# A change to a kernel

A Trainium2 kernel in Tile. Each change is traced through the code before it is run; then its result is given, and at the end why.

## The inputs

From the reference program:

~~~python
D_MODEL = 1024
BATCH = 1
SEQ = 256
DEPTH = 4
N_MIXERS = 3
N_MLA_LAYERS = (DEPTH + 2) // 3
N_SWA_LAYERS = (DEPTH + 1) // 3
N_FOX_LAYERS = DEPTH // 3
BLOCK = 128
NEG_INF = -1e30
RMS_EPS = 1e-6
LN_EPS = 1e-5
DEEPNORM_ALPHA = (2 * DEPTH) ** 0.25
DEEPNORM_BETA = (8 * DEPTH) ** -0.25
MLA_HEADS = 16
MLA_NOPE_DIM = 64
MLA_ROPE_DIM = 32
MLA_V_DIM = 64
MLA_Q_RANK = 384
MLA_KV_RANK = 256
ROPE_THETA = 10000.0
MLA_WIDTH = MLA_HEADS * MLA_V_DIM
MLA_IN = MLA_Q_RANK + MLA_KV_RANK + MLA_ROPE_DIM + MLA_WIDTH
SWA_Q_HEADS = 16
SWA_KV_HEADS = 4
SWA_GROUP = SWA_Q_HEADS // SWA_KV_HEADS
SWA_HEAD_DIM = 64
WINDOW = 128
SWA_WIDTH = SWA_Q_HEADS * SWA_HEAD_DIM
SWA_KV_WIDTH = SWA_KV_HEADS * SWA_HEAD_DIM
SWA_IN = 2 * SWA_WIDTH + 2 * SWA_KV_WIDTH
FOX_HEADS = 16
FOX_HEAD_DIM = 64
FOX_WIDTH = FOX_HEADS * FOX_HEAD_DIM
FOX_IN = 4 * FOX_WIDTH + FOX_HEADS
DEPTH_2 = 1
POOL_WINDOWS = (2, 4, 8, 16)
POOL_GROUPS = len(POOL_WINDOWS)
POOL_WIDTH = D_MODEL // 2
EPS = 1e-6
def setup_inputs(seed=0):
    out = dict(first_inputs(seed))
    for name, value in second_inputs(seed + 1).items():
        if name != "x":
            out[name + "_2"] = value
    return out
def setup_inputs(seed=0):
    import zlib
    import numpy as np
    out = dict(_drawn_inputs(seed))
    spreads = {}
    factors = {'mla_q_norm': 8.0,
     'mla_kv_norm': 8.0,
     'swa_sinks': 8.0,
     'b_ada_2': 4.449,
     'norm_mix_g_2': 8.0,
     'pool_scale_2': 3.227,
     'norm_ffn_g_2': 23.878,
     'norm_final_g_2': 7.813}
    for name, (base, spread) in spreads.items():
        noise = np.random.default_rng([zlib.crc32(name.encode()), seed]).standard_normal(out[name].shape)
        drawn = base * np.exp(spread * noise) if base else spread * noise
        out[name] = jnp.asarray(drawn.astype(out[name].dtype))
    for name, factor in factors.items():
        out[name] = (out[name] * factor).astype(out[name].dtype)
    return out
~~~

## The kernel

This version passes the check below. Parts that the changes do not touch are left out, as marked.

~~~python
from contextlib import ExitStack
import concourse.bass as bass
from concourse import mybir
F32 = mybir.dt.float32
F32R = mybir.dt.float32r
F16 = mybir.dt.float16
I32 = mybir.dt.int32
U32 = mybir.dt.uint32
AF = mybir.ActivationFunctionType
OP = mybir.AluOpType
AX = mybir.AxisListType
PSUM = bass.MemoryType.PSUM
D = 1024
# ... lines 14 to 16 left out
LOWEST = -3.0e38
CAND = [(a, 16 // (a + 1)) for a in range(16)]
NCAND = sum(n for _, n in CAND)
# ... lines 20 to 30 left out
class Stream:
    def __init__(self, tc, units, raws, his, los, narrow, lag=2):
# ... lines 33 to 35 left out
        self.raw, self.hi, self.lo = {}, {}, {}
# ... lines 37 to 45 left out
    def _dma(self):
        u = self.d
        ap, n = self.units[u]
        self.raw[u] = self._ring(self.raws, u).new(u)
        self.nc.sync.dma_start(self.raw[u][:, :n], ap)
        self.d += 1
    def _split_hi(self):
# ... lines 53 to 55 left out
        self.nc.scalar.copy(self.hi[u][:, :n], self.raw[u][:, :n])
        self.h += 1
    def _split_lo(self):
# ... lines 59 to 61 left out
        with self.tc.issue_after(self.hold) if self.hold else ExitStack():
            self.last = self.nc.vector.tensor_sub(self.lo[u][:, :n], self.raw[u][:, :n], self.hi[u][:, :n].bitcast(F32)).ins
        del self.raw[u]
        self.l += 1
    def pump(self, most=2):
        n = len(self.units)
        ready = self.h
        for _ in range(most):
# ... lines 70 to 86 left out
    def done(self, n=1):
        for _ in range(n):
# ... lines 89 to 92 left out
def build(ctx, tc, I, out, nu1, dbg=None):
    nc = tc.nc
    V, A, G, T, SY = nc.vector, nc.scalar, nc.gpsimd, nc.tensor, nc.sync
    dbg = dbg or {}
    pers = ctx.enter_context(tc.tile_pool(name="pers", bufs=1, side="left"))
    ringp = ctx.enter_context(tc.tile_pool(name="ringp", bufs=1, side="left"))
    sm = ctx.enter_context(tc.tile_pool(name="sm", bufs=4, side="left"))
    xts = ExitStack()
    xtp = xts.enter_context(tc.tile_pool(name="xtp", bufs=1, side="left"))
    xh = xtp.tile([128, 8, 256], F32R, name="xh")
    xl = xtp.tile([128, 8, 256], F32R, name="xl")
    def const(pool, name, shape=None, eng=None):
        src = I[name]
        t = pool.tile(list(shape or src.shape), src.dtype, name=name, tag=name)
        (eng or SY).dma_start(t, src)
        return t
    def bcast(pool, row, n, name, eng=None, bufs=None):
        t = pool.tile([128, n], F32, name=name, tag=name, bufs=bufs)
        (eng or SY).dma_start(t, row.to_broadcast([128, n]))
# ... lines 112 to 118 stand in the diff
    one = ExitStack()
    R1, H1 = 1, 4
    RP, HP = 3, 4
    NU1 = len(nu1) - 16
    ringq = one.enter_context(tc.tile_pool(name="ringq", bufs=1, side="right"))
    acts = one.enter_context(tc.tile_pool(name="acts", bufs=1, side="right"))
    first = ExitStack()
    fst = first.enter_context(tc.tile_pool(name="fst", bufs=1, side="right"))
    pacc = one.enter_context(tc.tile_pool(name="pacc", bufs=4, space=PSUM))
    ps_ = one.enter_context(tc.tile_pool(name="ps", bufs=2, space=PSUM))
    pt_ = one.enter_context(tc.tile_pool(name="pt", bufs=1, space=PSUM))
    po_ = one.enter_context(tc.tile_pool(name="po", bufs=1, space=PSUM))
    units = [(I["wall"][u, :, :n], n) for u, n in enumerate(nu1)]
    units += [(I["uT"][e], 1024) for e in range(128)] + [(I["v"][e], 1024) for e in range(128)]
    st = Stream(tc, units, [Ring(ringp, "raw", RP, F32), Ring(ringq, "rawq", R1, F32)],
                [Ring(ringp, "hi", HP, F32R), Ring(ringq, "hiq", H1, F32R)],
                [Ring(ringp, "lo", HP, F32R), Ring(ringq, "loq", H1, F32R)], NU1)
    def acc(name="acc"):
        return pacc.tile([128, 512], F32, name=name, tag="acc")
    mhalf = pers.tile([128, 2], F32, name="mhalf")
    G.memset(mhalf, -0.5)
    def rsqrt(v, n):
        y = sm.tile([128, n], F32, name="rs", tag=f"rs{n}")
        G.tensor_tensor(y, v, mhalf[:, 0:n], op=OP.pow)
        return y
    def split(src, hi, lo):
        A.copy(hi, src)
        V.tensor_sub(lo, src, hi.bitcast(F32))
    def transposed(src, i, affine=None):
        for g in range(2):
            p = ps_.tile([128, 512], F32, name="tp", tag="s")
            for k in range(4):
                T.transpose(p[:, k * 128:(k + 1) * 128], src[:, (4 * g + k) * 128:(4 * g + k + 1) * 128], ident)
# ... lines 152 to 154 left out
            if affine is None:
                split(pv, hi, lo)
            else:
                f = acts.tile([128, 4, 128], F32, name="aff", tag="P", bufs=2)
                for k in range(4):
                    sc, sh = (affine[c][:, 4 * g + k:4 * g + k + 1] for c in range(2))
                    if k < 2:
                        A.activation(f[:, k, :], pv[:, k, :], AF.Identity, scale=sc, bias=sh)
                    else:
                        V.tensor_scalar(f[:, k, :], pv[:, k, :], sc, sh, op0=OP.mult, op1=OP.add)
                split(f, hi, lo)
    def wst(p, w, kt=8, xs=None, off=0):
# ... lines 167 to 169 left out
        for wp, xp in ((h, xs[0]), (h, xs[1]), (l, xs[0])):
            for k in range(kt):
                T.matmul(p, wp[:, off + k * 128:off + (k + 1) * 128], xp[:, k, :], start=(n == 0), stop=(n == 3 * kt - 1))
                n += 1
    def xst(p, w, i, k0, kn, ncol, first, last, xs=None, off=0):
# ... lines 175 to 177 left out
        for xp, wp in ((xs[0], h), (xs[1], h), (xs[0], l)):
            for k in range(kn):
                T.matmul(p, xp[:, k0 + k, i * 128:(i + 1) * 128], wp[:, off + k * ncol:off + (k + 1) * ncol],
                         start=(first and n == 0), stop=(last and n == 3 * kn - 1))
                n += 1
    def xst_all(p, ws, i, spans, ncol):
        todo = [(c, u, k) for cs in ((0, 1), (2,)) for u, (k0, kn) in enumerate(spans) for c in cs for k in range(kn)]
        for m, (c, u, k) in enumerate(todo):
            x, w = (xl if c == 1 else xh), ws[u][c // 2]
            T.matmul(p, x[:, spans[u][0] + k, i * 128:(i + 1) * 128], w[:, k * ncol:(k + 1) * ncol], start=(m == 0), stop=(m == len(todo) - 1))
    cb = bcast(fst, I["c"], D, "cb")
    modT = pers.tile([128, 48], F32, name="modT")
    badaT = const(fst, "badaT")
    mod_n = [0]
    mod_t = {}
    def mod_load():
        n = len(mod_t)
        if n < 48:
            t = fst.tile([128, D], F32, name="wada", tag="wada", bufs=1)
            SY.dma_start(t, I["wadaT"][n])
            mod_t[n] = t
    def mod_step(k=1):
        for _ in range(k):
# ... lines 201 to 203 left out
            with tc.issue_after(st.last):
                V.tensor_tensor_reduce(mod_t[n], mod_t[n], cb, 1.0, 0.0, op0=OP.mult, op1=OP.add, accum_out=modT[:, n:n + 1])
            mod_n[0] += 1
            mod_load()
            if mod_n[0] == 48:
                V.tensor_add(modT, modT, badaT)
    def ln_front(i, y, gb, bb):
        z = acts.tile([128, D], F32, name="z", tag="z", bufs=2)
        st_ = sm.tile([128, 2, 6], F32, name="bn", tag="bn")
        for n in range(2):
            V.scalar_tensor_tensor(z[:, n * 512:(n + 1) * 512], xr[:, i, n * 512:(n + 1) * 512], ALPHA, y[n], op0=OP.mult, op1=OP.add)
            V.bn_stats(st_[:, n, :], z[:, n * 512:(n + 1) * 512])
        mv = sm.tile([128, 2], F32, name="mv", tag="mv")
        V.bn_aggr(mv, st_)
        v = sm.tile([128, 1], F32, name="ve", tag="ve")
        V.tensor_scalar_add(v, mv[:, 1:2], LN_EPS)
        rs = rsqrt(v, 1)
        for n in range(2):
            s = slice(n * 512, (n + 1) * 512)
            V.scalar_tensor_tensor(z[:, s], z[:, s], mv[:, 0:1], gb[:, s], op0=OP.subtract, op1=OP.mult)
            st.hold = V.scalar_tensor_tensor(xr[:, i, s], z[:, s], rs, bb[:, s], op0=OP.mult, op1=OP.add).ins
    cmask = const(acts, "cmask")
    class Attn:
        def __init__(self, npairs, v, vcol, sg, bias=None, fox=None, sink=None, half=0.5, rows=False, og=None):
            self.np, self.v, self.vcol, self.sg = npairs, v, vcol, sg
            self.bias, self.fox, self.sink, self.half, self.rows = bias, fox, sink, half, rows
            self.qk, self.P, self.PT = {}, {}, {}
            self.og = og or (ogh, ogl)
        def S(self, p):
# ... lines 233 to 252 stand in the diff
            if self.fox is not None:
                cq = self.fox[2][:, :, 2 * p:2 * p + 2]
                V.tensor_add(m, m, cq)
                V.tensor_sub(nm, cq, m)
            elif self.sink is not None:
                V.tensor_max(m, m, self.sink[:, p])
                V.tensor_scalar_mul(nm, m, -1.0)
            else:
                V.tensor_scalar_mul(nm, m, -1.0)
            for h in range(2):
                for t, (c0, kn) in enumerate(((0, 128), (128, 256))):
                    A.activation(P[:, h, c0:c0 + kn], P[:, h, c0:c0 + kn], AF.Exp, bias=nm[:, t, h:h + 1], accum_out=den[:, t, h:h + 1])
            if self.sink is not None:
                e = sm.tile([128, 2, 2], F32, name="es", tag="es")
                V.tensor_add(e, nm, self.sink[:, p])
                A.activation(e, e, AF.Exp)
                V.tensor_add(den, den, e)
            self.P[p] = (P, den)
        def norm(self, p):
            P, den = self.P[p]
            r = sm.tile([128, 2, 2], F32, name="rd", tag="rd")
            V.reciprocal(r, den)
            for h in range(2):
                for t, (c0, kn) in enumerate(((0, 128), (128, 256))):
                    V.tensor_scalar(P[:, h, c0:c0 + kn], P[:, h, c0:c0 + kn], r[:, t, h:h + 1], self.half, op0=OP.mult, op1=OP.mult)
        def Tr(self, p, h):
            P = self.P[p][0]
            if h == 0:
                self.PT[p] = acts.tile([128, 2, 384], F32, name="PT", tag="PT", bufs=2)
            t = pt_.tile([128, 512], F32, name="pt", tag="pt")
            for b in range(3):
                T.transpose(t[:, b * 128:(b + 1) * 128], P[:, h, b * 128:(b + 1) * 128], ident)
            A.copy(self.PT[p][:, h, :], t[:, 0:384])
            if h == 1:
                self.P.pop(p)
        def PV(self, p):
            PT = self.PT.pop(p)
            o = po_.tile([128, 256], F32, name="o", tag="o")
            for h in range(2):
                r = slice(h * 64, h * 64 + 64)
                c = self.vcol(p, h)
                T.matmul(o[r, 0:256], self.v[:, 0, c:c + 64], PT[:, h, 0:256], start=True, stop=False)
                T.matmul(o[r, 128:256], self.v[:, 1, c:c + 64], PT[:, h, 256:384], start=False, stop=True)
            if self.sg is not None:
                f = acts.tile([128, 256], F32, name="of", tag="of", bufs=2)
# ... lines 298 to 303 left out
    def gate_unit(sg, n):
        p = acc("gp")[:, 0:256]
        wst(p, st.take())
        st.done()
        th = acts.tile([128, 256], F32, name="th", tag="th", bufs=2)
        A.activation(th, p, AF.Tanh, scale=0.5)
        V.scalar_tensor_tensor(sg[:, n, :], th, 1.0, p, op0=OP.add, op1=OP.mult)
    def out_proj(at, drain, gb, bb, nxt_T):
# ... lines 312 to 319 left out
        y0 = [acc("y0a"), acc("y0b")]
        drain(op0)
        y1 = [acc("y1a"), acc("y1b")]
# ... lines 323 to 332 left out
    def run_layer(at, npairs, proj, gates, gb, bb, nxt_T, mods):
        gi = 0
        for p in range(npairs):
# ... lines 336 to 345 left out
            for _ in range(gates[p]):
# ... lines 347 to 368 left out
    def ln_bc(l):
        return (bcast(fst, I["ln_g"][l:l + 1], D, "lng"), bcast(fst, I["ln_b"][l:l + 1], D, "lnb"))
    sg = fst.tile([128, 8, 256], F32, name="sg")
    vt = fst.tile([128, 2, D], F32, name="vt")
    QK = tuple((2 * u, 2) for u in range(4))
    def layer_pool(name):
        es = ExitStack()
        return es, es.enter_context(tc.tile_pool(name=name, bufs=1, side="right"))
    def T_next(i):
        transposed(xr[:, i, :], i)
    def mla(j, l, tile1_T, nxt_T):
        gb, bb = ln_bc(l)
        es, lp = layer_pool(f"mla{j}")
        qn = const(lp, "mla_qn")
        kvn = const(lp, "mla_kvn")
        qtab = const(lp, "mla_qtab")
        ktab = const(lp, "mla_ktab")
        ws = [st.take() for _ in range(6)]
# ... lines 387 to 390 left out
        for i in range(2):
            pa = [acc("ha"), acc("hb")]
# ... lines 393 to 398 left out
            ss = sm.tile([128, 3], F32, name="ss", tag="ss")
            jk = acts.tile([128, 336], F32, name="jk", tag="PT", bufs=2)
            A.activation(jk, pa[0][:, 0:336], AF.Square, accum_out=ss[:, 0:1])
            A.activation(jk[:, 0:48], pa[1][:, 0:48], AF.Square, accum_out=ss[:, 1:2])
            A.activation(jk[:, 0:256], pa[1][:, 48:304], AF.Square, accum_out=ss[:, 2:3])
            v2 = sm.tile([128, 2], F32, name="v2", tag="v2")
            V.tensor_add(v2[:, 0:1], ss[:, 0:1], ss[:, 1:2])
            V.tensor_scalar(v2[:, 0:1], v2[:, 0:1], 1.0 / 384, RMS_EPS, op0=OP.mult, op1=OP.add)
            V.tensor_scalar(v2[:, 1:2], ss[:, 2:3], 1.0 / 256, RMS_EPS, op0=OP.mult, op1=OP.add)
            rs = rsqrt(v2, 2)
            cn = acts.tile([128, 768], F32, name="cn", tag="z", bufs=2)
# ... lines 410 to 414 left out
            kr = lp.tile([128, 32], F32, name="kr", tag="kr")
            V.tensor_mul(kr, pa[1][:, 304:336], ktab[:, i, 0, :])
            V.tensor_mul(rt[:, 0, 0:16], k2, ktab[:, i, 1, 0:16])
            V.tensor_mul(rt[:, 0, 16:32], k1, ktab[:, i, 1, 16:32])
            V.tensor_add(kr, kr, rt[:, 0, :])
            V.tensor_copy(cn[:, 640:768].rearrange("p (a b) -> p a b", a=4), kr[:, None, :].to_broadcast([128, 4, 32]))
# ... lines 421 to 423 left out
        def c_T(i, cn):
            for g, (b0, b1) in enumerate(((0, 4), (4, 6))):
                p = acc("cp")
                for b in range(b0, b1):
                    T.transpose(p[:, (b - b0) * 128:(b - b0 + 1) * 128], cn[:, b * 128:(b + 1) * 128], ident)
                for b in range(b0, b1):
                    pv = p[:, (b - b0) * 128:(b - b0 + 1) * 128]
                    if b == 5:
                        A.copy(kR[:, i * 128:(i + 1) * 128], pv)
# ... lines 433 to 435 left out
                    A.activation(hi, pv, AF.Copy, scale=sc)
                    V.scalar_tensor_tensor(lo, pv, sc, hi.bitcast(F32), op0=OP.mult, op1=OP.subtract)
# ... lines 438 to 444 left out
        for kt in kts:
            G.tensor_copy(kt[64:128, 0, :], kR[64:128, :])
            G.tensor_copy(kt[0:64, 1, :], kR[0:64, :])
        cq, ck = (ch[:, 0:3, :], cl[:, 0:3, :]), (ch[:, 3:5, :], cl[:, 3:5, :])
        for n in range(2):
            w = st.take()
            for i in range(2):
                p = acc("vp")
                xst(p, w, i, 0, 2, 512, True, True, xs=ck)
                A.copy(vt[:, i, n * 512:(n + 1) * 512], p)
            st.done()
        kw = [None]
        def proj(p, part):
            if part == 0:
# ... lines 459 to 461 left out
                pk = acc("kp")[:, 0:256]
# ... lines 463 to 465 left out
                A.copy(kt[0:64, 0, :], pk[0:64, :])
                V.tensor_copy(kt[64:128, 1, :], pk[64:128, :])
                w = proj.w = st.take()
                q = proj.q = acts.tile([128, 2, 256], F32, name="q", tag="q", bufs=2)
# ... lines 470 to 472 left out
            pq = acc("qp")[:, 0:256]
# ... lines 474 to 485 left out
        at = Attn(8, vt, lambda p, h: p * 128 + h * 64, sg, rows=True)
# ... lines 487 to 489 left out
    def pair_proj(at, units, ks=None, kreuse=None):
        def proj(p, part):
            if part == 0 and kreuse is None:
                pk = acc("kp")[:, 0:256]
                wst(pk, st.take())
                st.done()
                proj.k = acts.tile([128, 256], F32, name="k", tag="k", bufs=3)
                A.copy(proj.k, pk)
            if part == 1:
                pq = acc("qp")[:, 0:256]
                wst(pq, st.take())
                st.done()
                q = acts.tile([128, 256], F32, name="qq", tag="q", bufs=2)
                A.mul(q, pq, 0.125)
                at.qk[p] = (q, proj.k if kreuse is None else kreuse(p))
# ... lines 505 to 509 left out
    def swa(l, tile1_T, nxt_T):
        gb, bb = ln_bc(l)
        es, lp = layer_pool("swa")
        sink = bcast(lp, I["sink"], 32, "sink")
        sinkv = sink.rearrange("p (q t h) -> p q t h", q=8, t=2)
        ws = [st.take() for _ in range(2)]
        for i in range(2):
            p = acc("vp")[:, 0:256]
# ... lines 518 to 522 left out
            A.copy(vt[:, i, 0:256], p)
        kk = lp.tile([128, 2, 256], F32, name="kk")
        for n in range(2):
            p = acc("kp")[:, 0:256]
            wst(p, st.take())
            st.done()
            A.copy(kk[:, n, :], p)
        def bias(p, h):
            t = lp.tile([128, 256], F32, name="ab", tag="ab", bufs=4)
            G.tensor_scalar(t, dist, SLOPE[(2 * (p // 4) + h) * 4 + p % 4], None, op0=OP.mult)
            return t
        dist = const(lp, "dist")
        cache = {}
        def bias_c(p, h):
            if (p, h) not in cache:
                cache[p, h] = bias(p, h)
            return cache[p, h]
        at = Attn(8, vt, lambda p, h: (2 * (p // 4) + h) * 64, sg, bias=bias_c, sink=sinkv)
        proj = pair_proj(at, None, kreuse=lambda p: kk[:, p // 4, :])
        run_layer(at, 8, proj, (1,) * 8, gb, bb, nxt_T, 2)
        es.close()
    SLOPE = [-(2.0 ** (-0.5 * (h + 1))) for h in range(16)]
    def fox(l, tile1_T, nxt_T):
        gb, bb = ln_bc(l)
# ... lines 547 to 553 stand in the diff
                p = acc("vp")
                xst_all(p, ws[n * 4:n * 4 + 4], i, QK, 512)
                if i == 1:
                    st.done(4)
                A.copy(vt[:, i, n * 512:(n + 1) * 512], p)
            if i == 0:
                tile1_T()
        w = st.take()
        z = lp.tile([128, 2, 16], F32, name="fz", tag="fz")
        e = lp.tile([128, 2, 16], F32, name="fe", tag="fe")
        lf = lp.tile([128, 2, 16], F32, name="lf", tag="lf")
        p = acc("fp")
        n = 0
        for wp, xp in ((w[0], xh), (w[0], xl), (w[1], xh)):
            for k in range(8):
                T.matmul(p[0:16, 0:256], wp[:, k * 16:(k + 1) * 16], xp[:, k, :], start=(n == 0), stop=(n == 23))
                n += 1
        st.done()
        fT = lp.tile([16, 256], F32, name="fT", tag="nct")
        A.copy(fT, p[0:16, 0:256])
        p = acc("ft")
        for i in range(2):
            T.transpose(p[:, i * 16:(i + 1) * 16], fT[:, i * 128:(i + 1) * 128], ident[0:16, 0:16])
        for i in range(2):
            V.tensor_add(z[:, i, :], p[:, i * 16:(i + 1) * 16], bf)
        V.tensor_scalar_mul(e, z, -1.0)
        V.tensor_max(e, e, z)
        A.activation(e, e, AF.Exp, scale=-1.0)
        A.activation(e, e, AF.Ln, bias=1.0)
# ... lines 583 to 594 stand in the diff
            T.matmul(p[:, 16:32], tri[:, 0:128], lf[:, 1, :], start=False, stop=True)
            V.tensor_copy(ctok.rearrange("p a b -> p (a b)"), p[:, 0:32])
        at = Attn(8, vt, lambda p, h: p * 128 + h * 64, sg, fox=(selk, nct, ctok))
        proj0 = pair_proj(at, None)
        def proj(p, part):
            proj0(p, part)
            if p == 1 and part == 0:
                cums()
        proj.gate = proj0.gate
# ... lines 604 to 618 stand in the diff
        s2 = sm.tile([128, 2], F32, name="s2", tag="s2")
        for n in range(2):
            A.activation(z[:, n * 512:(n + 1) * 512], xr[:, i, n * 512:(n + 1) * 512], AF.Square, accum_out=s2[:, n:n + 1])
        ss = sm.tile([128, 1], F32, name="s1", tag="s1")
        V.tensor_add(ss, s2[:, 0:1], s2[:, 1:2])
        V.tensor_scalar(ss, ss, 1.0 / D, RMS_EPS, op0=OP.mult, op1=OP.add)
        rs = rsqrt(ss, 1)
        for n in range(2):
            st.hold = V.tensor_scalar_mul(z[:, n * 512:(n + 1) * 512], xr[:, i, n * 512:(n + 1) * 512], rs).ins
        return z
    def affine(norm, sc, sh):
        a = acts.tile([128, 8], F32, name="affa", tag="affa")
        V.scalar_tensor_tensor(a, modT[:, sc * 8:sc * 8 + 8], 1.0, norm, op0=OP.add, op1=OP.mult)
# ... lines 632 to 651 stand in the diff
        ws = [st.take() for _ in range(4)]
        for i in range(2):
            p = acc("vp")
            xst_all(p, ws, i, QK, 512)
            if i == 1:
                st.done(4)
            if i == 0:
                tile1_T()
            A.copy(vm[:, i, :], p)
        big = lp.tile([128, 2176], F32, name="big", tag="big")
        ub = big[:, 0:1088].rearrange("p (g t) -> p g t", g=4)
        wsum = big[:, 1088:2176].rearrange("p (g t) -> p g t", g=4)
        dif = lp.tile([128, 4, 256], F32, name="dif", tag="t1")
        G.memset(ub[:, :, 0:16], 0.0)
        G.memset(wsum[:, :, 0:16], 0.0)
        for n in range(4):
            p = acc("up")[:, 0:256]
            wst(p, st.take())
            st.done()
            A.copy(ub[:, n, 16:272], p)
        def pool_front():
# ... lines 673 to 679 left out
            for g in range(4):
                V.tensor_mul(dif[:, g, 0:16], dif[:, g, 0:16], icnt[:, g, :])
                V.scalar_tensor_tensor(dif[:, g, 16:], dif[:, g, 16:], 0.5 ** (g + 1), ub[:, g, 32:272], op0=OP.mult, op1=OP.subtract)
            V.tensor_sub(dif[:, :, 0:16], dif[:, :, 0:16], ub[:, :, 16:32])
        pl_ = []
        def pool_back():
            pl = lp.tile([128, 2, 4, 256], F32R, name="pl", tag="big")
            plh, pll = pl[:, 0], pl[:, 1]
            pl_.extend((plh, pll))
            for g in range(4):
                p = acc("pp")[:, 0:256]
                T.matmul(p, poolw[:, g, :], dif[:, g, :], start=True, stop=True)
                f = acts.tile([128, 256], F32, name="of", tag="of", bufs=2)
                V.tensor_scalar(f, p, pscale[:, g:g + 1], 0.5, op0=OP.mult, op1=OP.mult)
                split(f, plh[:, g, :], pll[:, g, :])
# ... lines 695 to 708 stand in the diff
            st.done()
            d = acts.tile([128, 256], F32, name="kq", tag="k" if part == 0 else "q", bufs=3 if part == 0 else 2)
            if part == 0:
                proj.k, proj.pr = d, pr
                proj.g = lambda: rope(d, pr, 0)
            else:
                rope(d, pr, 1)
                at.qk[p] = (d, proj.k)
        def gate(dst):
            pg = acc("gp")[:, 0:256]
            wst(pg, st.take())
            st.done()
            A.activation(dst, pg, AF.Tanh, scale=0.5)
# ... lines 722 to 743 left out
        for u in range(4):
            w = st.take()
            for m in range(2):
                n = 2 * u + m
                p = acc("bp")[:, 0:256]
                wst(p, w, 4, pl_, off=m * 512)
                V.scalar_tensor_tensor(t1[:, n, :], sgt[:, n, :], 1.0, p, op0=OP.add, op1=OP.mult)
            st.done()
            if u == 1:
                at.norm(3)
                at.Tr(3, 0)
            if u == 2:
                at.Tr(3, 1)
# ... lines 757 to 763 stand in the diff
            gate(th)
            if n % 2 == 0:
                w = st.take()
            p = acc("ba")[:, 0:256]
            wst(p, w, 4, og, off=(n % 2) * 512)
            if n % 2:
                pass
            f = acts.tile([128, 256], F32, name="of", tag="of", bufs=2)
            V.scalar_tensor_tensor(f, th, 1.0, p, op0=OP.add, op1=OP.mult)
            V.tensor_add(f, f, t1[:, n, :])
            split(f, mh[:, n, :], ml[:, n, :])
            if n % 2:
                st.done()
        ws = [st.take() for _ in range(8)]
        aff = affine(ngf, 4, 3)
        for i in range(2):
            y = [acc("ya"), acc("yb")]
# ... lines 781 to 787 left out
            for n in range(2):
                s = slice(n * 512, (n + 1) * 512)
                t = lp.tile([128, 512], F32, name="gy")
                V.tensor_mul(t, y[n], g1[:, s])
# ... lines 792 to 797 left out
    def dump(name, ap):
        if name in dbg:
            SY.dma_start(dbg[name], ap)
    mod_load()
    th0 = acts.tile([128, D], F32, name="th0", tag="z", bufs=2)
    st.pump(2)
    T_next(0)
    A.activation(th0, cb, AF.Tanh, scale=0.5)
    V.scalar_tensor_tensor(cb, th0, 1.0, cb, op0=OP.add, op1=OP.mult)
# ... lines 807 to 825 left out
    fox(2, lambda: T_next(1), T_next)
# ... lines 827 to 843 left out
    SY.dma_start(xsp, xr)
    xp.close()
    two = ExitStack()
    pa = two.enter_context(tc.tile_pool(name="pa", bufs=4, space=PSUM))
    pu = two.enter_context(tc.tile_pool(name="pu", bufs=4, space=PSUM))
    pe = two.enter_context(tc.tile_pool(name="pe", bufs=1, side="right"))
# ... lines 850 to 852 left out
    def scr(*dims, dt=F32):
# ... lines 854 to 858 left out
        if dt is not F32:
# ... lines 860 to 865 left out
    SY.dma_start(skT, I["skT"])
    io50 = scr(NCAND)
    SY.dma_start(io50, I["iota"][:, 0:NCAND])
# ... lines 869 to 871 left out
    SY.dma_start(iof, I["iota16"])
# ... lines 873 to 875 left out
    sc2 = [scr(128) for _ in range(2)]
# ... lines 877 to 888 left out
    def top16(val, idx, src, tmp):
        V.max(val[:, 0:8], src)
        V.max_index(idx[:, 0:8], val[:, 0:8], src)
        V.match_replace(tmp, val[:, 0:8], src, LOWEST)
        V.max(val[:, 8:16], tmp)
        V.max_index(idx[:, 8:16], val[:, 8:16], tmp)
    for m in range(16):
        p = pu.tile([128, 512], F32, name="u", tag="u")
        wst(p[:, 0:256], st.take())
        st.done()
        A.copy(qT[:, m, :], p[:, 0:256])
        if m % 2 == 1:
            p = pa.tile([128, 512], F32, name="sp", tag="acc")
            for b in range(2):
                for t in range(2):
                    T.matmul(p[:, (t * 2 + b) * 128:(t * 2 + b + 1) * 128], qT[:, m - 1 + b, t * 128:(t + 1) * 128], skT[:, m - 1 + b, :], start=True, stop=True)
            A.copy(sc[:, :, m - 1:m + 1, :], p.rearrange("p (t b n) -> p t b n", t=2, b=2))
# ... lines 906 to 909 left out
    def routing():
# ... lines 911 to 915 left out
        for dst, x0, x1 in ((cand, s0, s1), (cidx, i0, i1)):
            o = 0
            for a, n in CAND:
                if n == 1:
                    V.tensor_add(dst[:, :, :, o:o + 8], x0[:, :, :, a:16], x1[:, :, :, 0:1].to_broadcast([128, 2, 8, 8]))
                    break
                V.tensor_add(dst[:, :, :, o:o + n], x1[:, :, :, 0:n], x0[:, :, :, a:a + 1].to_broadcast([128, 2, 8, n]))
# ... lines 923 to 930 left out
        V.tensor_sub(gg, cv, cv[:, :, :, 0:1].to_broadcast([128, 2, 8, 16]))
        A.activation(gg, gg, AF.Exp)
        yield 0.7
        for t in range(2):
            for h in range(8):
                V.tensor_tensor(oh, io50[:, None, :].to_broadcast([128, 16, NCAND]), cpf[:, t, h, :, None].to_broadcast([128, 16, NCAND]), op=OP.is_equal)
                V.tensor_mul(oh, oh, cidx[:, t, h, None, :].to_broadcast([128, 16, NCAND]))
                V.reduce_sum(ef[:, t, h, :], oh, axis=AX.X)
                yield 2.7
        V.reduce_sum(gs, gg, axis=AX.X)
        V.reciprocal(gs, gs)
        V.tensor_mul(gg, gg, gs[:, :, :, None].to_broadcast([128, 2, 8, 16]))
        yield 1.0
        V.tensor_copy(ei, ef)
        V.tensor_scalar(ii, ei, 7, None, op0=OP.logical_shift_right)
        V.tensor_copy(ef, ii)
        V.tensor_scalar(ei, ei, 127, None, op0=OP.bitwise_and)
        V.tensor_copy(cpf, ei)
        yield 1.0
        for n, (src, dst) in enumerate(((ef, iT), (cpf, jT), (gg, None))):
            p = pa.tile([128, 512], F32, name="tp", tag="acc")
            for t in range(2):
                T.transpose(p[:, t * 128:(t + 1) * 128], src[:, t].rearrange("p h k -> p (h k)"), ident)
            if dst is not None:
                A.copy(dst, p[:, 0:256])
# ... lines 956 to 962 left out
    def u_pair(e):
        p = pu.tile([128, 512], F32, name="u", tag="u")
# ... lines 965 to 969 left out
        if c < 256:
            A.activation(AH[:, e:e + 2, c:], pv[:, :, c:], AF.Gelu)
        if c > 0:
            A.activation(pv[:, :, :c], pv[:, :, :c], AF.Gelu)
# ... lines 974 to 976 left out
    def onehots(g):
# ... lines 978 to 980 left out
        V.tensor_tensor(oj, iof, jT[:, None, t0:t0 + TG].to_broadcast([128, 128, TG]), op=OP.is_equal)
        oi = og[:, 1]
        V.tensor_tensor(oi, iof, iT[:, None, t0:t0 + TG].to_broadcast([128, 128, TG]), op=OP.is_equal)
        for c in range(2):
            V.tensor_mul(og[:, c], oi, g2[:, c, None, t0:t0 + TG].to_broadcast([128, 128, TG]))
        oh_t[g] = oj, og
    HG = TG // 2
    def gates_mm(g):
        oj, og = oh_t.pop(g)
        g_t[g] = []
        for s in range(2):
            p = pa.tile([128, HG * 128], F32, name="g", tag="acc")
            for t in range(HG):
                for c in range(2):
                    T.matmul(p[:, t * 128:(t + 1) * 128], oj[:, :, s * HG + t], og[:, c, :, s * HG + t], start=(c == 0), stop=(c == 1))
            g_t[g].append(p)
    def gates_apply(g):
        for s, p in enumerate(g_t.pop(g)):
            pv = p.rearrange("p (t i) -> p i t", t=HG)
            ts = slice(g * TG + s * HG, g * TG + (s + 1) * HG)
            if E[0] < 128:
                A.mul(AH[:, E[0]:, ts], pv[:, E[0]:, :], 1.0 / GSCALE)
            a = AH[:, :E[0], ts]
            V.scalar_tensor_tensor(a, pv[:, :E[0], :], 1.0 / GSCALE, a, op0=OP.mult, op1=OP.mult)
# ... lines 1005 to 1032 left out
    y = [[pa.tile([128, 512], F32, name="y", tag="acc") for n in range(2)] for t in range(2)]
    xts.close()
    xtp = two.enter_context(tc.tile_pool(name="fin", bufs=1, side="left"))
    fin = flat
    g2b, gfb = fin[:, 4 * D:5 * D], fin[:, 5 * D:6 * D]
    xb = fin[:, 6 * D:8 * D].rearrange("p (t d) -> p t d", t=2)
    wh_t = {}
    LAST = 4
    def v_front(e):
        a = AH[:, e, :]
        wh = xtp.tile([128, 256], F32R, name="wh", tag="wh", bufs=LAST)
        A.copy(wh, a)
# ... lines 1045 to 1047 left out
    def v_mm(e, w, t, n):
        wh, wl = wh_t[e]
        for c, (a, b) in enumerate(((wh, w[0]), (wl, w[0]), (wh, w[1]))):
            T.matmul(y[t][n], a[:, t * 128:(t + 1) * 128], b[:, n * 512:(n + 1) * 512],
# ... lines 1052 to 1056 left out
        for t in range(2):
            for n in range(2):
                v_mm(e, w, t, n)
        wh_t.pop(e)
        st.done()
    def v_last():
        for e in range(129 - LAST, 128):
            v_front(e)
        ws = [st.take() for _ in range(LAST)]
        for t in range(2):
            for n in range(2):
                for u in range(LAST):
                    v_mm(128 - LAST + u, ws[u], t, n)
    v_front(0)
# ... lines 1071 to 1083 stand in the diff
    for t in range(2):
        z, q = fin[:, (2 * t) * D:(2 * t + 1) * D], fin[:, (2 * t + 1) * D:(2 * t + 2) * D]
        for n in range(2):
            s = slice(n * 512, (n + 1) * 512)
            V.tensor_mul(z[:, s], y[t][n], g2b[:, s])
            V.tensor_add(z[:, s], z[:, s], xb[:, t, s])
        s2 = sm.tile([128, 2], F32, name="s2", tag="s2")
        for n in range(2):
            A.activation(q[:, n * 512:(n + 1) * 512], z[:, n * 512:(n + 1) * 512], AF.Square, accum_out=s2[:, n:n + 1])
        ss = sm.tile([128, 1], F32, name="s1", tag="s1")
        V.tensor_add(ss, s2[:, 0:1], s2[:, 1:2])
        V.tensor_scalar(ss, ss, 1.0 / D, RMS_EPS, op0=OP.mult, op1=OP.add)
        rs = rsqrt(ss, 1)
        for n in range(2):
            s = slice(n * 512, (n + 1) * 512)
            V.scalar_tensor_tensor(z[:, s], z[:, s], rs, gfb[:, s], op0=OP.mult, op1=OP.mult)
            SY.dma_start(out[t][:, s], z[:, s])
    two.close()
def _layout(inp):
# ... lines 1103 to 1109 left out
    def xst(W, k0, kn, c0, n):
        units.append(W[k0 * 128:(k0 + kn) * 128, c0:c0 + n].reshape(kn, 128, n).transpose(1, 0, 2).reshape(128, -1))
# ... lines 1112 to 1116 left out
    def mla(j):
        W = a["mla_w_in"][j]
        for n in range(2):
            for k0, kn in ((0, 3), (3, 3), (6, 2)):
                xst(W, k0, kn, n * 336, 336)
        G = W[:, 672:]
        for n in range(4):
            wst(G, r(n * 128, n * 128 + 128))
# ... lines 1125 to 1131 left out
        ev = np.concatenate([r(64), r(64, 96), r(80, 96), r(64, 80)])
        od = np.concatenate([r(64, 96), r(80, 96), r(64, 80), r(64)])
        gi = 4
        gates = (0, 0, 0, 2, 0, 0, 0, 2)
        for p in range(8):
            if p % 4 == 0:
                units.append(np.concatenate(
                    [kn_[:, (p + m) * 128:(p + m + 1) * 128].reshape(2, 128, 128).transpose(1, 0, 2).reshape(128, 256) for m in range(4)], 1))
            units.append(np.concatenate(
                [Q[:, 2 * p + h, (ev, od)[h]].reshape(3, 128, 128).transpose(1, 0, 2).reshape(128, 384) for h in range(2)], 1))
            for _ in range(gates[p]):
                wst(G, r(gi * 128, gi * 128 + 128))
# ... lines 1144 to 1146 left out
    W = a["swa_w_in"][0]
# ... lines 1148 to 1152 left out
    for p in range(8):
        cols = np.concatenate([r(h * 64, h * 64 + 64) for h in hp[p]])
        wst(W, cols)
        wst(W, 1536 + cols)
    outp(a["swa_w_out"][0].reshape(16, 64, D)[[h for q in hp for h in q]].reshape(D, D))
    W = a["fox_w_in"][0]
    for n in range(2):
        for u in range(4):
            xst(W, 2 * u, 2, 2048 + n * 512, 512)
    wst(W, 3072 + r(16))
    for p in range(8):
        c = r(p * 128, p * 128 + 128)
        wst(W, 1024 + c)
        wst(W, c)
# ... lines 1167 to 1179 stand in the diff
        wst(W, 2048 + 256 * p + 128 + r(128))
    for b, B in enumerate((a["w_branch_pool_2"][0], a["w_branch_attn_2"][0])):
        for u in range(4):
            if b:
                wst(W, 3072 + 256 * u + r(128))
            units.append(np.concatenate(
                [B[:, (2 * u + m) * 128:(2 * u + m + 1) * 128].reshape(4, 128, 128).transpose(1, 0, 2).reshape(128, 512) for m in range(2)], 1))
            if b:
                wst(W, 3072 + 256 * u + 128 + r(128))
    outp(a["w_out_2"][0])
    for m in range(16):
        wst(a["peer_wq_2"][0], r(m * 128, m * 128 + 128))
    nu1 = [u.shape[1] for u in units]
    wall = np.zeros((len(units), 128, 1024), f)
    for n, u in enumerate(units):
        wall[n, :, :u.shape[1]] = u
    def colT(v):
        return np.ascontiguousarray(v.reshape(-1, 128).T)
    o = {"wall": wall, "x": a["x"].reshape(2, 128, D), "ln_g": a["ln_g"], "ln_b": a["ln_b"]}
    o["mla_qn"] = np.ascontiguousarray(a["mla_q_norm"].reshape(2, 3, 128).transpose(2, 0, 1))
    o["mla_kvn"] = np.ascontiguousarray(a["mla_kv_norm"].reshape(2, 2, 128).transpose(2, 0, 1))
    o["sink"] = np.ascontiguousarray(np.stack([a["swa_sinks"][0][[hp[p][h] for p in range(8) for _ in range(2) for h in range(2)]]]))
    o["b_f"] = a["fox_b_f"]
    o["c"] = a["c_2"]
    o["wadaT"] = np.ascontiguousarray(a["w_ada_2"][0].T).reshape(48, 128, D)
    o["badaT"] = colT(a["b_ada_2"][0])
    o["norm_mix"] = colT(a["norm_mix_g_2"][0])
    o["norm_ffn"] = colT(a["norm_ffn_g_2"][0])
    o["norm_final"] = a["norm_final_g_2"].reshape(1, D)
    o["pool_w"] = np.ascontiguousarray(a["pool_w_2"][0].transpose(1, 0, 2))
    o["pool_scale"] = colT(a["pool_scale_2"][0])
    o["skT"] = np.ascontiguousarray(a["peer_sub_keys_2"][0].reshape(16, 128, 128).transpose(2, 0, 1))
# ... lines 1212 to 1218 stand in the diff
    dq, dk = np.meshgrid(r(128), r(256), indexing="ij")
# ... lines 1220 to 1227 stand in the diff
    c, s = np.cos(ang).astype(f), np.sin(ang).astype(f)
    sc = f(96 ** -0.5)
    rp = np.concatenate([c.T, c.T, -s.T, s.T], 0) * sc
    nope = np.full((64, 256), sc, f)
    o["mla_qtab"] = np.ascontiguousarray(np.stack([np.concatenate([nope, rp], 0), np.concatenate([rp, nope], 0)], 1))
    kt = np.stack([np.concatenate([c, c], 1), np.concatenate([-s, s], 1)], 1)
    o["mla_ktab"] = np.ascontiguousarray(kt.reshape(2, 128, 2, 32).transpose(1, 0, 2, 3))
# ... lines 1235 to 1251 stand in the diff
    o["iota"] = np.ascontiguousarray(np.broadcast_to(r(128).astype(f)[None], (128, 128)))
    return o, nu1
_OUTS = [((2, 128, D), "float32")]
def kernel(**inputs):
    import numpy as _np
    import concourse.bacc as _bacc
    import concourse.tile as _tile
    from concourse.bass_utils import run_bass_kernel_spmd as _run
    arrays, nu1 = _layout(inputs)
    nc = _bacc.Bacc("TRN2", target_bir_lowering=False, num_devices=1)
    arrays = {k: _np.ascontiguousarray(v) for k, v in arrays.items()}
    I = {k: nc.dram_tensor(k, v.shape, mybir.dt.from_np(v.dtype), kind="ExternalInput").ap() for k, v in arrays.items()}
    out = nc.dram_tensor("out_0_dram", (2, 128, D), F32, kind="ExternalOutput").ap()
    with _tile.TileContext(nc) as tc:
        with ExitStack() as ctx:
            build(ctx, tc, I, out, nu1)
    r = _run(nc, [arrays], core_ids=[0])
    return r.results[0]["out_0_dram"].reshape(1, 256, D)
~~~

## The check

Each version is built for the chip and then run in the instruction-level simulator with its race detector on. The run must end, and the outputs must be finite and agree with the reference within bounds. A version can fail by a data race, a semaphore race, a deadlock, NaN or inf, wrong values, a read of memory that it has not written, or a refusal by the build. The simulator fills memory that was never written with NaN and refuses most reads of bytes that still belong to an earlier tile. Tile gives a tile its slot at its first write; tiles of one tag take their slots in the order in which the code first writes them, while other ready work may be reordered; a deadlock over slots is found when the kernel is built. The race detector takes semaphore waits and drains, with what follows from them, as order. Queue order serves between TensorE's matmuls and transposes, except in the row-tile case below; on another engine it does not order a compute instruction's write after an earlier compute instruction's read, whatever the distance. It also counts as data races, when nothing orders them, two engines on one PSUM bank and 32-partition quadrant, reads included; two matmuls from different row tiles of one tiling mode into one bank and quadrant; and two Pool instructions in which different Q7 cores both read or both write the same 16 partitions, the cores being counted from each operand's start partition. A wait on an engine's compute instruction covers its earlier compute instructions. Most reads of SBUF or PSUM bytes last written under another tensor's name are refused, padding included.

## Change 1, to the kernel above

~~~diff
--- before.py
+++ after.py
@@ -112,7 +112,9 @@
         return t
     xp = ExitStack()
     xr = xp.enter_context(tc.tile_pool(name="xp", bufs=1, side="right")).tile([128, 2, D], F32, name="xr")
-    xsp = ctx.enter_context(tc.tile_pool(name="dr", bufs=1, space=bass.MemoryType.DRAM)).tile([128, 2, D], F32, name="xsp")
+    drp = ctx.enter_context(tc.tile_pool(name="dr", bufs=1, space=bass.MemoryType.DRAM))
+    xsp = drp.tile([128, 2, D], F32, name="xsp")
+    modr = drp.tile([48, 128], F32, name="modr")
     for i in range(2):
         SY.dma_start(xr[:, i, :], I["x"][i])
     ident = const(pers, "ident")
@@ -233,20 +235,22 @@
             q, k = self.qk.pop(p)
             P = acts.tile([128, 2, 384], F32, name="P", tag="P", bufs=2)
             m = sm.tile([128, 2, 2], F32, name="m4", tag="m4")
-            for h in range(2):
-                s = ps_.tile([128, 512], F32, name="s", tag="s")
-                for t, (c0, kn) in enumerate(((0, 128), (128, 256))):
+            s = [ps_.tile([128, 512], F32, name="s", tag="s") for _ in range(2)]
+            for t, (c0, kn) in enumerate(((0, 128), (128, 256))):
+                for h in range(2):
                     if self.rows:
                         ql, kr = q[:, h, t * 128:(t + 1) * 128], k[:, h, 0:kn]
                     else:
                         r = slice(h * 64, h * 64 + 64)
                         ql, kr = q[r, t * 128:(t + 1) * 128], k[r, 0:kn]
-                    T.matmul(s[:, c0:c0 + kn], ql, kr, start=True, stop=self.fox is None)
-                    if self.fox is not None:
-                        T.matmul(s[:, c0:c0 + kn], self.fox[0][:, 2 * p + h, :], self.fox[1][:, 0:kn], start=False, stop=True)
-                for t, (c0, kn) in enumerate(((0, 128), (128, 256))):
+                    T.matmul(s[h][:, c0:c0 + kn], ql, kr, start=True, stop=self.fox is None)
+                if self.fox is not None:
+                    for h in range(2):
+                        T.matmul(s[h][:, c0:c0 + kn], self.fox[0][:, 2 * p + h, :], self.fox[1][:, 0:kn], start=False, stop=True)
+            for t, (c0, kn) in enumerate(((0, 128), (128, 256))):
+                for h in range(2):
                     b = self.bias(p, h) if self.bias else cmask
-                    V.tensor_tensor_reduce(P[:, h, c0:c0 + kn], s[:, c0:c0 + kn], b[:, 256 - kn:256], 1.0, LOWEST,
+                    V.tensor_tensor_reduce(P[:, h, c0:c0 + kn], s[h][:, c0:c0 + kn], b[:, 256 - kn:256], 1.0, LOWEST,
                                            op0=OP.add, op1=OP.max, accum_out=m[:, t, h:h + 1])
             nm = sm.tile([128, 2, 2], F32, name="nm4", tag="nm4")
             den = sm.tile([128, 2, 2], F32, name="den4", tag="den4")
@@ -547,7 +551,9 @@
         es, lp = layer_pool("fox")
         bf = bcast(lp, I["b_f"], 16, "b_f")
         tri = const(lp, "tri")
-        selk = const(lp, "selk")
+        selr = const(lp, "selk")
+        selk = lp.tile([48, 16, 128], F32R, name="selr")
+        G.tensor_copy(selk, selr)
         ws = [st.take() for _ in range(8)]
         for i in range(2):
             for n in range(2):
@@ -583,12 +589,14 @@
         V.tensor_scalar_min(lf, z, 0.0)
         V.tensor_sub(lf, lf, e)
         ctok = lp.tile([128, 2, 16], F32, name="ctok", tag="ctok")
-        nct = lp.tile([16, 256], F32, name="nct", tag="nct")
+        nct = lp.tile([48, 256], F32R, name="nct2")
+        G.memset(nct.bitcast(F32), 0.0)
         def cums():
             p = acc("cT")
             for i in range(2):
                 T.matmul(p[0:16, i * 128:256], lf[:, i, :], tri[:, 0:256 - i * 128], start=(i == 0), stop=(i == 1))
-            A.mul(nct, p[0:16, 0:256], -1.0)
+            A.mul(nct[0:16, :], p[0:16, 0:256], -1.0)
+            V.scalar_tensor_tensor(nct[32:48, :], p[0:16, 0:256], -1.0, nct[0:16, :].bitcast(F32), op0=OP.mult, op1=OP.subtract)
             p = acc("ct")
             T.matmul(p[:, 0:16], tri[:, 0:128], lf[:, 0, :], start=True, stop=True)
             T.matmul(p[:, 16:32], tri[:, 128:256], lf[:, 0, :], start=True, stop=False)
@@ -604,15 +612,8 @@
         run_layer(at, 8, proj, (1,) * 8, gb, bb, nxt_T, 2)
         es.close()
     sgm = None
-    def gate_row(n0, name, pool, bufs=None):
-        t = pool.tile([128, D], F32, name=name, tag=name, bufs=bufs)
-        dg = acts.tile([128, D], F32, name="dg", tag="z", bufs=2)
-        for k in range(8):
-            V.tensor_scalar_mul(dg[:, k * 128:(k + 1) * 128], ident, modT[:, n0 + k:n0 + k + 1])
-        for n in range(2):
-            p = acc("gr")
-            T.matmul(p, ones, dg[:, n * 512:(n + 1) * 512], start=True, stop=True)
-            A.copy(t[:, n * 512:(n + 1) * 512], p)
+    def gate_row(t, n0):
+        SY.dma_start(t, modr[n0:n0 + 8, :].rearrange("(o a) b -> o (a b)", o=1).to_broadcast([128, D]))
         return t
     def rms_front(i):
         z = acts.tile([128, D], F32, name="z", tag="z", bufs=2)
@@ -632,20 +633,24 @@
         return a, modT[:, sh * 8:sh * 8 + 8]
     ngm = const(pers, "norm_mix")
     ngf = const(pers, "norm_ffn")
-    ones = const(pers, "ones")
     def mix_T(i):
         if i == 0:
             mod_step(48)
             mix_T.aff = affine(ngm, 1, 0)
+            p = ps_.tile([128, 512], F32, name="tp", tag="s")
+            T.transpose(p[0:48, 0:128], modT, ident)
+            mrow = sm.tile([48, 128], F32, name="mrow", bufs=1)
+            A.copy(mrow, p[0:48, 0:128])
+            SY.dma_start(modr, mrow)
         transposed(rms_front(i), i, mix_T.aff)
     def mix(tile1_T):
         first.close()
         es, lp = layer_pool("mix")
         rc = const(lp, "rope_c")
         rsn = const(lp, "rope_s")
-        rperm = const(lp, "rope_p")
         icnt = const(lp, "icnt")
         poolw = const(lp, "pool_w")
+        g1 = gate_row(lp.tile([128, D], F32, name="g1"), 16)
         pscale = const(lp, "pool_scale")
         vm = lp.tile([128, 2, 512], F32, name="vm")
         og = [lp.tile([128, 4, 256], F32R, name=n) for n in ("omh", "oml")]
@@ -695,14 +700,12 @@
         sgt = lp.tile([128, 8, 256], F32, name="sgt")
         at = Attn(4, vm, lambda p, h: p * 128 + h * 64, None, og=og)
         def rope(dst, pr, t):
-            raw = acts.tile([128, 256], F32, name="rw", tag="of", bufs=2)
-            A.copy(raw, pr)
-            pp = acc("rp")[:, 0:256]
-            T.matmul(pp, rperm, raw, start=True, stop=True)
-            V.tensor_mul(dst, raw, rc[:, t, :])
-            r2 = acts.tile([128, 256], F32, name="r2", tag="th", bufs=2)
-            V.tensor_mul(r2, pp, rsn[:, t, :])
-            V.tensor_add(dst, dst, r2)
+            rw = acts.tile([128, 256], F32, name="rw", tag="of", bufs=2)
+            for a in range(4):
+                A.copy(rw[a * 32:a * 32 + 32, :], pr[(a ^ 1) * 32:(a ^ 1) * 32 + 32, :])
+            V.tensor_mul(dst, pr, rc[:, t, :])
+            V.tensor_mul(rw, rw, rsn[:, t, :])
+            V.tensor_add(dst, dst, rw)
         def proj(p, part):
             pr = acc("kp")[:, 0:256]
             wst(pr, st.take())
@@ -757,7 +760,6 @@
         at.PV(3)
         mm = lp.tile([128, 2, 8, 256], F32R, name="mm", tag="big")
         mh, ml = mm[:, 0], mm[:, 1]
-        g1 = gate_row(16, "g1", lp)
         w = None
         for n in range(8):
             th = acts.tile([128, 256], F32, name="th", tag="th", bufs=2)
@@ -1071,13 +1073,7 @@
     for e in range(128 - LAST):
         v_unit(e)
         if e == 66:
-            dg = fin[:, 0:D]
-            for c in range(8):
-                V.tensor_scalar_mul(dg[:, c * 128:(c + 1) * 128], ident, modT[:, 40 + c:41 + c])
-            for n in range(2):
-                p = pu.tile([128, 512], F32, name="g", tag="u")
-                T.matmul(p, ones, dg[:, n * 512:(n + 1) * 512], start=True, stop=True)
-                A.copy(g2b[:, n * 512:(n + 1) * 512], p)
+            gate_row(g2b, 40)
             SY.dma_start(gfb, I["norm_final"].to_broadcast([128, D]))
             SY.dma_start(xb, xsp)
     v_last()
@@ -1167,13 +1163,14 @@
         wst(W, 3088 + c)
     outp(a["fox_w_out"][0])
     mla(1)
+    rot = np.concatenate([r(8), r(16, 40), r(8, 16), r(40, 64)])
     W = a["w_in_2"][0]
     for u in range(4):
         xst(W, 2 * u, 2, 512 + 1024, 512)
     for n in range(4):
         wst(W, r(n * 128, n * 128 + 128))
     for p in range(4):
-        c = r(p * 128, p * 128 + 128)
+        c = p * 128 + np.concatenate([rot, 64 + rot])
         wst(W, 1024 + c)
         wst(W, 2048 + 256 * p + r(128))
         wst(W, 512 + c)
@@ -1212,7 +1209,6 @@
     o["uT"] = np.ascontiguousarray(a["peer_u_2"][0].reshape(128, 128, 8, 128).transpose(0, 3, 2, 1)).reshape(128, 128, 1024)
     o["v"] = a["peer_v_2"][0].reshape(128, 128, 1024)
     o["ident"] = np.eye(128, dtype=f)
-    o["ones"] = np.ones((128, 128), f)
     q, k = np.meshgrid(r(128), r(128), indexing="ij")
     cm = np.where(k <= q, 0.0, -1e30).astype(f)
     o["cmask"] = np.concatenate([np.zeros((128, 128), f), cm], 1)
@@ -1220,8 +1216,9 @@
     dist = dq + 128 - dk
     o["dist"] = np.where((dist >= 0) & (dist < 128), dist, 1e32).astype(f)
     o["tri"] = np.concatenate([(q <= k).astype(f), np.ones((128, 128), f)], 1)
-    sel = np.zeros((16, 16, 128), f)
+    sel = np.zeros((48, 16, 128), f)
     sel[r(16), r(16)] = 1
+    sel[r(16) + 32, r(16)] = 1
     o["selk"] = sel
     inv = f(10000.0) ** (-np.arange(0, 32, 2, dtype=f) / f(32))
     ang = np.arange(256, dtype=f)[:, None] * inv[None]
@@ -1235,17 +1232,11 @@
     inv = f(500000.0) ** (-np.arange(8, dtype=f) / f(8))
     ang = np.arange(256, dtype=f)[:, None] * inv[None]
     c, s = np.cos(ang).astype(f).T, np.sin(ang).astype(f).T
-    C1 = np.concatenate([c, c, np.ones((48, 256), f)], 0)
-    S1 = np.concatenate([-s, s, np.zeros((48, 256), f)], 0)
+    C1 = np.concatenate([c, c, np.ones((48, 256), f)], 0)[rot]
+    S1 = np.concatenate([-s, s, np.zeros((48, 256), f)], 0)[rot]
     C, S = np.tile(C1, (2, 1)), np.tile(S1, (2, 1))
     o["rope_c"] = np.ascontiguousarray(np.stack([C, C * f(0.125)], 1))
     o["rope_s"] = np.ascontiguousarray(np.stack([S, S * f(0.125)], 1))
-    pm = np.zeros((128, 128), f)
-    for h in range(2):
-        for d in range(8):
-            pm[h * 64 + d + 8, h * 64 + d] = 1
-            pm[h * 64 + d, h * 64 + d + 8] = 1
-    o["rope_p"] = pm
     ic = np.stack([1.0 / np.minimum(r(256) + 1, w) for w in (2, 4, 8, 16)]).astype(f)
     o["icnt"] = np.ascontiguousarray(np.broadcast_to(ic[None, :, 0:16], (128, 4, 16)))
     o["iota16"] = np.ascontiguousarray(np.broadcast_to(r(128).astype(np.float16)[None, :, None], (128, 128, TG)))
~~~

### Trace

**Step 1. The hunks.**
- a. New DRAM tile `modr` [48,128].
- b. `Attn.S`: both tag-`s` PSUM tiles are live together, and the loops become t outer, h inner.
- c. `selk` becomes a [48,16,128] F32R copy of `selr`, made on GpSimd.
- d. `nct` becomes a [48,256] F32R tile named `nct2`, with a memset; hi part in rows 0:16, lo part in rows 32:48.
- e. `gate_row` becomes a broadcast DMA from `modr`.
- f. `ones` is removed; `mix_T` transposes `modT` into a tag-`s` tile, copies it to `mrow` and DMAs it to `modr`; `rperm` is removed; `g1` moves early.
- g. `rope` uses four partition-shifted ScalarE copies out of `pr`, and VectorE reads `pr`.
- h, i. The late `g1` and the `g2b` matmul block are replaced by DMAs.
- j. Host: `rot` columns, `sel` with 48 rows, permuted tables, `rope_p` and `ones` dropped.

**Step 2. Slots in b.** `ps_` has `bufs=2`. `s[0]` is first written at (t=0,h=0), `s[1]` at (t=0,h=1). Can both be held without a cycle? Their readers are the four `tensor_tensor_reduce` calls inside the same `S`, and earlier tag-`s` tiles are read by code traced earlier. Two tiles fit two slots.

**Step 3. Accumulation flags in b.** Fox, pair p. At t=0: `s[0][:,0:128]` with start, `s[1][:,0:128]` with start, then one selector matmul without start into each. At t=1: `s[0][:,128:384]` with start clears that bank's bits but not its data. The t=0 group is finished by then and columns 0:128 are only read afterwards. The Trainium skill, "PSUM — Partial Sum Buffer", states that `first_mm` clears bits over one bank only. Two live tiles sit in different banks, so interleaving h=0 and h=1 disturbs neither group.

**Step 4. Row tiles in b.** With `rows` false, h=0 contracts over partitions 0:64 and h=1 over 64:128. These are different row tiles, now adjacent, but they write different banks.

The selector matmul changes from K=16 to K=48, starting at partition 0. Does it share a tiling mode with the K=64 score matmuls? The Trainium skill, "Advanced Engine Details and Errata", lists tilings of 64×64 and 32×32. Sixteen rows fit a 32-row tile. Forty-eight rows do not, and need the 64-row tile at row 0, the same size as the score matmul.
- `s[0]`: the score is at rows 0:64 and the selector at rows 0:48, so both use the same row tile and queue order serves.
- `s[1]`: the score uses `q[64:128]`, `k[64:128]`, the row tile at 64. The selector uses `self.fox[0][:, 2 * p + 1, :]` and `self.fox[1][:, 0:kn]`, the row tile at 0. Both write `s[1][:, c0:c0 + kn]` on all 128 partitions, so same bank and all four quadrants.

The TensorE order at p=0, t=0 is score→s0, score→s1, selector→s0, selector→s1, then at t=1 score→s0, score→s1. Tile gives two TensorE instructions queue order only, and the check does not accept that across row tiles.

Does a wait fall between them by chance? The selector waits on GpSimd (`selk`), ScalarE and VectorE (`nct`). Those producers follow the `cT` matmuls in `cums`, not the score matmul into `s[1]`. The t=1 score into `s[1]` follows the t=0 selector with no reader between, because the reductions all come after both t trips. Nothing therefore orders either pair.

Before the change, h=1 paired a 64-row tile with a 32-row tile, two different modes, which explains why that version escaped the rule. The finding is a bank conflict in `s[1]` from the first fox pair onward. It depends on K=48 being counted in the 64-row mode.

**Step 5. Operands of c and d.**
- `G.tensor_copy(selk, selr)`: SBUF to SBUF, both starting at partition 0, same cores. It writes every byte of `selk` before the first read.
- The tile's name `"selr"` differs from the constant's name and tag `"selk"`, so the two use separate slots.
- `nct2` no longer shares tag `nct` with `fT`. The memset covers all 48 rows, so rows 16:32 hold 0 and meet zero rows of `sel`.
- The `scalar_tensor_tensor` has one PSUM input, one SBUF input at partition 0, and its output at partition 32. It has no two SBUF inputs in different quadrants.
- It reads `nct[0:16]`, written by `A.mul`, so it waits on ScalarE. That wait also separates the two engines' reads of the `cT` bank.
- Values: hi = round(−p), lo = −p − hi, and selector rows r and r+32 add them to give −p.
- One accumulation group now mixes an fp32 score matmul with an F32R selector matmul. The memset also writes an F32R tile through an F32 view. The Trainium skill does not say whether the build accepts either, so a refusal remains possible but is not shown.
- Space: `selk` adds 16·128·4 = 8 KiB per partition in the fox pool and `nct2` 1 KiB. The total cannot be formed from the printed lines.

**Step 6. `modr` in e, f, h, i.** After `mod_step(48)`, `modT` is complete, including the `badaT` add. The transpose gives `p[0:48,0:128]`, which is copied to `mrow` and stored whole into `modr`. Row n0+k, element q equals `modT[q, n0+k]`, feature k·128+q, which matches the old diagonal-and-ones result. Rows 16:24 and 40:48 are in range and contiguous, 1024 elements each.

Is `g1`'s DMA traced after `mix_T(0)`? The call lines are left out. `mix` receives `tile1_T` and at once uses `xh`, which `mix_T(0)` produces. `modr` is a pool tile, so Tile orders the load after the store, as for any tracked tile. `g2b` is a slice of `flat`, whose dependencies are tracked. The new tag-`s` tile is released by the `mrow` copy before `transposed` needs its second slot.

**Step 7. `rope` in g and j.** `rot` has 8+24+8+24 = 64 entries. Positions 0:8 hold dims 0:8 and positions 32:40 hold dims 8:16. Swapping 32-blocks (a^1: 0↔1, 2↔3) puts x2 under −s and x1 under +s. Other positions meet S=0 times finite data. q and k share `c`, so their dot product is unchanged, and v is not permuted.

ScalarE and VectorE both read the `pr` bank, with no data dependency between the copies and `V.tensor_mul(dst, pr, ...)`. Tile serialises two engines on one bank within a tensor, which closes it. `pr` is held longer than before, through the four copies and `V.tensor_mul(dst, pr, ...)`, but the `rp` slot is gone, so each `rope` call takes one `acc` tile fewer. The mix attention's score matmuls have K=64 only, with one row tile per bank.

**Step 8. Weighing.** Steps 2, 3, 6 and 7 close. A build refusal from step 5 would come first but rests on behaviour the printed lines do not show. The conflict of step 4 occurs on every schedule in layer 2: the K=48 selector at row tile 0 and the h=1 score at row tile 64 write `s[1]` with only queue order between them. The forecast is a data race reported as a PSUM bank conflict.

Verdict before the run: it fails with a data race (chance of passing: 30 in 100).

### Result

The version failed with a data race.

~~~text
PsumBankConflict: PSUM bank conflict (core 0): PE WRITE(s_3394) and the earlier PE WRITE(s_3394) both use PSUM bank 5, partitions 0-31, and nothing orders them: the earlier instruction is PE instruction #1685 and engine PE is only synchronized with PE instructions through #1680. PSUM collision: two Tensor Engine matmuls from different row tiles (stationary operands at SBUF partitions 64 and 0, tiling mode 64x128) write the same PSUM bank quadrant (partitions 0-127 and 0-127) without ordering. The PE array runs different row tiles of one tiling mode concurrently; on trn2 this is NRT error 1004 (PSUM_COLLISION) at 4 or more fp32 columns per matmul and silently wrong sums at 1-2 columns.
Prior Instruction I-3396 :  PE Matmult out=[dt.float32@s_3394_set:[[512, 128], [1, 128]]] in=[dt.float32@k_3257_set+16384:[[256, 64], [1, 128]], dt.float32@qq_3296_set+16384:[[256, 64], [1, 128]]] start_tensor_calc=True stop_tensor_calc=False tile_size=(64, 128) tile_position=(64, 0) 
Current Instruction I-3398 :  PE Matmult out=[dt.float32@s_3394_set:[[512, 128], [1, 128]]] in=[dt.float32r@nct2_3218_set:[[256, 48], [1, 128]], dt.float32r@selr_3020_set+128:[[2048, 48], [1, 128]]] start_tensor_calc=False stop_tensor_calc=True tile_size=(64, 128) tile_position=(0, 0) 
~~~

## Why change 1 failed

Another version passed the same check. Against the failing version:

~~~diff
--- before.py
+++ after.py
@@ -246,7 +246,8 @@
                     T.matmul(s[h][:, c0:c0 + kn], ql, kr, start=True, stop=self.fox is None)
                 if self.fox is not None:
                     for h in range(2):
-                        T.matmul(s[h][:, c0:c0 + kn], self.fox[0][:, 2 * p + h, :], self.fox[1][:, 0:kn], start=False, stop=True)
+                        r = slice(h * 64, h * 64 + 48)
+                        T.matmul(s[h][:, c0:c0 + kn], self.fox[0][r, p, :], self.fox[1][r, 0:kn], start=False, stop=True)
             for t, (c0, kn) in enumerate(((0, 128), (128, 256))):
                 for h in range(2):
                     b = self.bias(p, h) if self.bias else cmask
@@ -552,7 +553,7 @@
         bf = bcast(lp, I["b_f"], 16, "b_f")
         tri = const(lp, "tri")
         selr = const(lp, "selk")
-        selk = lp.tile([48, 16, 128], F32R, name="selr")
+        selk = lp.tile([128, 8, 128], F32R, name="selr")
         G.tensor_copy(selk, selr)
         ws = [st.take() for _ in range(8)]
         for i in range(2):
@@ -589,14 +590,15 @@
         V.tensor_scalar_min(lf, z, 0.0)
         V.tensor_sub(lf, lf, e)
         ctok = lp.tile([128, 2, 16], F32, name="ctok", tag="ctok")
-        nct = lp.tile([48, 256], F32R, name="nct2")
+        nct = lp.tile([128, 256], F32R, name="nct2")
         G.memset(nct.bitcast(F32), 0.0)
         def cums():
             p = acc("cT")
             for i in range(2):
                 T.matmul(p[0:16, i * 128:256], lf[:, i, :], tri[:, 0:256 - i * 128], start=(i == 0), stop=(i == 1))
-            A.mul(nct[0:16, :], p[0:16, 0:256], -1.0)
-            V.scalar_tensor_tensor(nct[32:48, :], p[0:16, 0:256], -1.0, nct[0:16, :].bitcast(F32), op0=OP.mult, op1=OP.subtract)
+            for h in range(0, 128, 64):
+                A.mul(nct[h:h + 16, :], p[0:16, 0:256], -1.0)
+                V.scalar_tensor_tensor(nct[h + 32:h + 48, :], p[0:16, 0:256], -1.0, nct[h:h + 16, :].bitcast(F32), op0=OP.mult, op1=OP.subtract)
             p = acc("ct")
             T.matmul(p[:, 0:16], tri[:, 0:128], lf[:, 0, :], start=True, stop=True)
             T.matmul(p[:, 16:32], tri[:, 128:256], lf[:, 0, :], start=True, stop=False)
@@ -1216,9 +1218,10 @@
     dist = dq + 128 - dk
     o["dist"] = np.where((dist >= 0) & (dist < 128), dist, 1e32).astype(f)
     o["tri"] = np.concatenate([(q <= k).astype(f), np.ones((128, 128), f)], 1)
-    sel = np.zeros((48, 16, 128), f)
-    sel[r(16), r(16)] = 1
-    sel[r(16) + 32, r(16)] = 1
+    sel = np.zeros((128, 8, 128), f)
+    for h in range(2):
+        for b in (0, 32):
+            sel[h * 64 + b + 2 * r(8) + h, r(8)] = 1
     o["selk"] = sel
     inv = f(10000.0) ** (-np.arange(0, 32, 2, dtype=f) / f(32))
     ang = np.arange(256, dtype=f)[:, None] * inv[None]
~~~

The change widens the fox selector matmul from 16 to 48 contraction rows (`selk` `[48, 16, 128]`, `nct` `[48, 256]`), still starting at partition 0. The message shows it as `tile_size=(64, 128)`, the mode of the score matmul.

For h=1 the score I-3396 reads `q[r, ...]` and `k[r, 0:kn]` at partitions 64:128, `tile_position=(64, 0)`. The selector I-3398 runs at `(0, 0)`; `selr_3020_set+128` is head 1, so p=0. Both write 128 columns of `s[1]`, bank 5, with queue order only.

The rule stands in the message and in the Trainium skill, "PSUM — Partial Sum Buffer": matmuls from different row tiles of one tiling mode may not write one bank and quadrant unordered. Both give error 1004 at 4 or more fp32 columns, and these two write 128, so a run on the chip would be expected to return that error (not run).

The original kernel also paired these two matmuls in one bank. Its 16-row selector likely used a 32-row mode, outside the rule.

The repair is a cure. `r = slice(h * 64, h * 64 + 48)` puts the h=1 selector at partitions 64:112, the row tile of its score, where queue order serves. The `[128, ...]` shapes, the loop `for h in range(0, 128, 64)` and the new `sel` supply the hi and lo rows there.

The trace in hindsight. Step 4 decided it, naming the reported pair; the message confirms the 64-row mode for 48 rows.

False in step 4: "Those producers follow the `cT` matmuls". The GpSimd copy into `selk` depends on the `selr` load, not on `cums`. The finding stands.

Step 4's 32-row mode for the original selector is an inference, and its second pair (t=0 selector, t=1 score) is not reported; the repair puts it in one row tile too. Step 6's order of `g1` after `mix_T(0)` rested on left-out lines.

Step 5's doubts are settled for the build: the fp32 and F32R group and the memset through `bitcast(F32)` were accepted, and both stand in the passing version.

To carry over. When a change alters the contraction rows or start partition of a matmul, work out its tiling mode and row tile again. Compare them with every other matmul that writes the same PSUM bank and quadrant with only queue order between them.
